# A change to a kernel

A Trainium2 kernel in Tile. Each change is traced through the code before it is run; then its result is given, and at the end why.

## The inputs

From the reference program:

~~~python
D_MODEL = 1024
BATCH = 1
SEQ = 512
DEPTH = 2
CHUNK = 64
Q_BLOCK = 128
A_WIDTH = D_MODEL // 2
CONV_WIDTH = 31
B_WIDTH = D_MODEL // 2
LRU_BLOCKS = 8
LRU_BLOCK_DIM = B_WIDTH // LRU_BLOCKS
LRU_CONV_WIDTH = 4
LRU_C = 8.0
IN_WIDTH = 2 * A_WIDTH + 2 * B_WIDTH
DIFF_HEADS = D_MODEL // 128
DIFF_HEAD_DIM = 64
DIFF_V_DIM = 2 * DIFF_HEAD_DIM
QK_WIDTH = DIFF_HEADS * 2 * DIFF_HEAD_DIM
V_WIDTH = DIFF_HEADS * DIFF_V_DIM
ROPE_THETA = 10000.0
D_FF = ((8 * D_MODEL // 3 + 255) // 256) * 256
LN_EPS = 1e-5
DN_ALPHA = (2 * DEPTH) ** 0.25
DN_BETA = (8 * DEPTH) ** -0.25
N_EVEN = (DEPTH + 1) // 2
N_ODD = DEPTH // 2
NEG_INF = -1e30
HEAD_DIM = 64
H_SB = 4
H_FOX = 4
H_MLA = 4
H_DIL = 4
N_HEADS_OUT = H_SB + H_FOX + H_MLA + H_DIL
D_MIX = N_HEADS_OUT * HEAD_DIM
MLA_Q_LORA = 256
MLA_KV_LORA = 128
MLA_NOPE = 64
MLA_ROPE = 32
MLA_V = HEAD_DIM
DIL_BRANCHES = ((128, 1), (512, 4), (2048, 16))
N_BR = len(DIL_BRANCHES)
N_SB = 3 * H_SB * HEAD_DIM
N_GROUPS = 4
TOP_K = 2
def setup_inputs(seed=0):
    out = dict(first_inputs(seed))
    for name, value in second_inputs(seed + 1).items():
        if name != "x":
            out[name + "_2"] = value
    return out
def setup_inputs(seed=0):
    import zlib
    import numpy as np
    out = dict(_drawn_inputs(seed))
    spreads = {}
    factors = {'even_b_in': 3.58,
     'even_conv_b': 4.077,
     'even_cnorm_g': 5.371,
     'even_cnorm_b': 6.999,
     'even_lru_conv_b': 3.647,
     'even_b_a': 42.303,
     'even_b_x': 33.098,
     'odd_subln_g': 5.683,
     'b_forget_2': 8.0,
     'g_cq_2': 8.0,
     'g_ckv_2': 5.064,
     'g_head_2': 3.994,
     'b_group_2': 23.966,
     'b_expert_2': 8.0}
    for name, (base, spread) in spreads.items():
        noise = np.random.default_rng([zlib.crc32(name.encode()), seed]).standard_normal(out[name].shape)
        drawn = base * np.exp(spread * noise) if base else spread * noise
        out[name] = __import__('jax').numpy.asarray(drawn.astype(out[name].dtype))
    for name, factor in factors.items():
        out[name] = (out[name] * factor).astype(out[name].dtype)
    return out
~~~

## The kernel

This version passes the check below. Parts that the changes do not touch are left out, as marked.

~~~python
import math
from types import SimpleNamespace
from functools import partial
from itertools import cycle
from contextlib import ExitStack, contextmanager, nullcontext
import numpy as np
import concourse.bass as bass
import concourse.tile as tile
from concourse import mybir
from concourse._compat import with_exitstack
F32 = mybir.dt.float32
F32R = mybir.dt.float32r
BF16 = mybir.dt.bfloat16
I32 = mybir.dt.int32
AF = mybir.ActivationFunctionType
ALU = mybir.AluOpType
AX = mybir.AxisListType.X
PSUM = bass.MemoryType.PSUM
DRAM = bass.MemoryType.DRAM
P = 128
T = 512
NT = T // P
D = 1024
KD = D // P
DFF = 2816
ALPHA = math.sqrt(2.0)
LN_EPS = 1e-5
LAMBDA_INIT = 0.8 - 0.6 * math.exp(-0.3)
NEG = -1e30
NE = 16
DE = 512
MAXB = NE + 7
SUREB = 8
FG = (7, 7, 8)
# ... lines 35 to 54 left out
_CF = {}
def _consts():
    parts = []
    at = 0
    def add(name, a):
        nonlocal at
        a = np.asarray(a, np.float32).reshape(P, -1)
        _CF[name] = (at, a.shape[1])
        at += a.shape[1]
        parts.append(a)
# ... lines 65 to 79 left out
    add("iota", np.tile(f[None, :], (P, 1)))
# ... lines 81 to 83 left out
    add("some", np.tile(128.0 * np.arange(4)[None, :] + 0.5, (P, 1)))
# ... lines 85 to 101 left out
    return np.concatenate(parts, axis=1)
CONSTS = _consts()
class _Net:
    def __init__(self, ctx, tc, a, out):
# ... lines 106 to 113 left out
        self.psum = pool("psum", space=PSUM)
        self.n = 0
        self.xT = [self.keep.tile([P, KD, T], F32R, name=f"xT{i}") for i in range(2)]
        self.xs = [self.keep.tile([P, D], F32, name=f"x{i}") for i in range(NT)]
        self.lg = self.keep.tile([P, NT, 20], F32, name="lg")
        self.gates = self.keep.tile([P, 3, NT], F32, name="gates")
        self.raws, self.parts = [], []
# ... lines 121 to 130 left out
        nc.vector.tensor_copy(self.identb, self.c("ident"))
        self.ident = self.c("ident")
# ... lines 133 to 140 left out
    def load_masks(self):
        nc = self.nc
        nf, nm = _CF["masks"]
        self.cb = self.const.tile([P, nm], BF16, name="cb")
        with self.tc.tile_pool(name="init", bufs=1) as pool:
            raw = pool.tile([P, nm // 2], F32, name="rawc")
            for h in range(2):
                cs = slice(h * nm // 2, (h + 1) * nm // 2)
                nc.scalar.dma_start(raw, self.a["consts"][:, nf + cs.start:nf + cs.stop])
                nc.vector.tensor_copy(self.cb[:, cs], raw)
    def c(self, name):
        o, n = _CF[name]
        return self.cf[:, o:o + n]
# ... lines 154 to 160 left out
    def uid(self, s):
        self.n += 1
        return f"{s}_{self.n}"
    def banks(self, **bufs):
        free = iter(range(8))
        self.bank = {tag: cycle([next(free) for _ in range(n)]) for tag, n in bufs.items()}
    def ps(self, tag):
        return self.psum.tile([P, T], F32, tag=f"bank{next(self.bank[tag])}", name=self.uid(tag))
    def sm(self, shape, dtype=F32, tag=None, bufs=None):
        tag = tag or "sm" + "x".join(map(str, shape)) + str(dtype)[-4:]
        return self.small.tile(shape, dtype, tag=tag, name=self.uid("sm"), bufs=bufs)
    def split(self, hi, lo, x, eng=None):
        ins = self.nc.scalar.activation(hi, x, AF.Copy)
        self.last_lo = (eng or self.nc.vector).tensor_sub(lo, x, hi)
        return ins
# ... lines 176 to 179 left out
    def ring_tiles(self, pool, raws, parts):
        self.raws = self.raws + [pool.tile([P, 2048], F32, name=self.uid("raw")) for _ in range(raws)]
        self.parts = self.parts + [tuple(pool.tile([P, 2048], F32R, name=self.uid("wpart")) for _ in range(2))
                                   for _ in range(parts)]
        self.at = [0, 0]
    @contextmanager
    def ring_order(self, order, pool=None):
        parts = self.parts
        more = [tuple(pool.tile([P, 2048], F32R, name=self.uid("wmore")) for _ in range(2))] if pool else []
        self.parts, self.at[1] = [(parts + more)[n] for n in order], 0
        yield
        self.parts, self.at[1] = parts, 0
    def after_norm(self, wait=True):
        return self.tc.issue_after(self.ln_end.ins) if wait and self.ln_end else nullcontext()
    def weights(self, ap, kk, meanwhile=None, wait=False, pieces=1):
# ... lines 195 to 199 left out
        for i in range(pieces):
            cs = slice(i * n // pieces, (i + 1) * n // pieces)
# ... lines 202 to 209 left out
        mm = self.nc.tensor.matmul
        mm(out, lhsT=ls[0], rhs=rs[0], start=start, stop=False)
        mm(out, lhsT=ls[0], rhs=rs[1], start=False, stop=False)
        mm(out, lhsT=ls[1], rhs=rs[0], start=False, stop=stop)
    def stationary(self, w, xT, cols, ps=None, toks=slice(0, T)):
        ps = self.ps("mm") if ps is None else ps
# ... lines 216 to 227 left out
    def first_group(self, items, xT, rows):
        turn0, turn1, gain = self.late_ln(rows, on_pool=True)
        with self.tc.manual_schedule(engines={self.nc.tensor.engine}):
# ... lines 231 to 233 left out
    def project(self, hT, chunks, kts, scale, tile_major):
        nc = self.nc
        for half in range(2):
            cs = slice(half * T, half * T + T)
# ... lines 238 to 242 left out
            last = half == 1 and tile_major
            order = [(w, i) for i in range(NT) for w in ws] if last else [(w, i) for w in ws for i in range(NT)]
            for (w, k0, kk), i in order:
                if ps[i] is None:
                    ps[i] = self.ps("mm")
                for k in range(kk):
                    self.mm3(ps[i], [h[:, k0 + k, i * P:(i + 1) * P] for h in hT], [t[:, k] for t in w],
                             k0 + k == 0, k0 + k == kts - 1)
                if k0 + kk == kts:
                    nc.vector.scalar_tensor_tensor(self.xs[i][:, cs], self.xs[i][:, cs], scale, ps[i],
                                                   op0=ALU.mult, op1=ALU.add)
                    if last:
                        yield i,
    def project_half(self, hT, half, chunk, scale, k0):
        w, n = self.weights(*chunk), chunk[1]
        for i in range(NT):
            x, ps = self.xs[i][:, half * T:half * T + T], self.ps("mm")
            for k in range(n):
                self.mm3(ps, [h[:, k0 + k, i * P:(i + 1) * P] for h in hT], [t[:, k] for t in w], k == 0, k == n - 1)
            self.nc.vector.scalar_tensor_tensor(x, x, scale, ps, op0=ALU.mult, op1=ALU.add)
    def project_tiles(self, hT, chunks, scale):
        ws = [self.weights(*c) for c in chunks]
        for i in range(NT):
            for half in range(2):
                x, ps, n = self.xs[i][:, half * T:half * T + T], self.ps("mm"), chunks[half][1]
                for k in range(n):
                    self.mm3(ps, [h[:, k, i * P:(i + 1) * P] for h in hT], [t[:, k] for t in ws[half]], k == 0, k == n - 1)
                self.nc.vector.scalar_tensor_tensor(x, x, scale, ps, op0=ALU.mult, op1=ALU.add)
            yield i,
    def ln_rows(self, li, t):
        self.nc.sync.dma_start(t, self.a["rows"][li:li + 1].to_broadcast([P, 2, D]))
# ... lines 274 to 284 stand in the diff
        nc.vector.tensor_scalar(rs, mv[:, 1:2], eps, None, op0=ALU.add)
        self.rsqrt(rs, 1)
        nc.vector.scalar_tensor_tensor(nm, mv[:, 0:1], -1.0, rs, op0=ALU.mult, op1=ALU.mult)
# ... lines 288 to 298 stand in the diff
        for h in range(2):
            ps = self.ps(bank)
            for f in range(4):
                nc.tensor.transpose(ps[:, f * P:(f + 1) * P], self.xs[i][:, (4 * h + f) * P:(4 * h + f + 1) * P],
                                    self.ident)
            for f in range(4):
                n, fs = 4 * h + f, slice(f * P, (f + 1) * P)
                g, b = self.col("ln_g", 8 * li + n), self.col("ln_b", 8 * li + n)
                if h:
                    nc.scalar.activation(bufs[h][:, fs], ps[:, fs], AF.Identity, bias=b, scale=g)
                else:
# ... lines 310 to 320 stand in the diff
        nc = self.nc
        mm = nc.tensor.matmul
        gb = self.ln_rows(li, self.raws[1].rearrange("p (a d) -> p a d", a=2))
        turned, stats = {}, {}
        def turn(i, h):
            ps, buf = self.ps("s"), self.grab()
            for f in range(4):
                fs = slice((4 * h + f) * P, (4 * h + f + 1) * P)
                nc.tensor.transpose(ps[:, f * P:(f + 1) * P], self.xs[i][:, fs], self.ident)
            if h:
                nc.scalar.activation(buf, ps, AF.Copy)
            else:
                nc.vector.tensor_copy(buf, ps)
            turned[i, h] = buf
        def logits(i):
            z = self.ps("o")[:, :20]
            for k in range(KD):
                mm(z, lhsT=turned[i, k // 4][:, k % 4 * P:(k % 4 + 1) * P], rhs=self.route_w[:, k, :20],
                   start=k == 0, stop=k == KD - 1)
            self.drop(turned[i, 0], turned[i, 1])
            rs, nm = stats[i]
            t = self.lg[:, i]
            nc.vector.scalar_tensor_tensor(t, self.route_sum[:, :20], nm, self.route_sum[:, 20:], op0=ALU.mult, op1=ALU.add)
            nc.vector.scalar_tensor_tensor(t, z, rs, t, op0=ALU.mult, op1=ALU.add)
        def norm(i):
            x = self.xs[i]
            rs, nm = stats[i]
            nc.scalar.activation(x, x, AF.Identity, bias=nm, scale=rs)
            nc.gpsimd.tensor_mul(x, x, gb[0])
            with self.tc.issue_after(self.last_rsqrt.ins):
                nc.gpsimd.tensor_add(x, x, gb[1])
        for i in range(NT):
            fs = steps(i)
            n = len(fs) // 2
            for f in fs[:n]:
                f()
            if i:
                turn(i - 1, 1)
            for f in fs[n:]:
                f()
# ... lines 361 to 367 stand in the diff
        logits(NT - 1)
        norm(NT - 1)
    def late_ln(self, buf, bank="s", on_pool=False):
        def turn(i):
            self.ln_turned(NT - 2 + i, self.late_li, [buf[:, i, :T], buf[:, i, T:]], bank)
            self.ln_end = self.last_lo
            self.hold = i == 0
        def gain():
            g, b = self.ln_rows(self.late_li, buf)
            eng = self.nc.gpsimd if on_pool else self.nc.vector
            with self.tc.issue_after((self.last_rsqrt if on_pool else self.ln_end).ins):
                for x in self.xs:
# ... lines 380 to 400 stand in the diff
        for h in range(2):
            self.split(self.xT[0][:, 2 * g + h], self.xT[1][:, 2 * g + h], x[:, h * T:(h + 1) * T])
    def load_x(self):
        for i in range(NT):
            self.nc.scalar.dma_start(self.xs[i], self.a["xtok"][:, i * D:(i + 1) * D])
    def ffn(self, l, li):
        nc, tc, a, xT = self.nc, self.tc, self.a, self.xT
        with tc.tile_pool(name=f"ffn{l}", bufs=1) as pool, self.ring_order(((0, 1, 2, 3), (2, 3, 0, 1))[l], pool):
            rows = pool.tile([P, 2, D], F32, name=self.uid("rows"))
            m0 = 0
            for g, n in enumerate(FG):
                hT = [pool.tile([P, n, T], F32R, tag=f"h{i}", name=self.uid("h")) for i in range(2)]
                m = 0
                while m < n:
                    first = g == 0 and m == 0
                    step = 2 if first else 1
                    items = []
                    for j in range(step):
                        w = self.weights(a["gu"][l, m0 + m + j], KD, wait=not first, pieces=1 + first)
                        items += [(w, slice(0, P)), (w, slice(P, 2 * P))]
                    ps = self.first_group(items, xT, rows) if first else self.stationary_group(items, xT)
                    for j in range(step):
                        s = pool.tile([P, T], F32, tag="silu", name=self.uid("silu"), bufs=2)
                        nc.scalar.activation(s, ps[2 * j], AF.Silu)
                        nc.vector.tensor_mul(s, s, ps[2 * j + 1])
                        self.split(hT[0][:, m + j], hT[1][:, m + j], s)
                    m += step
                chunks = []
                for half in range(2):
                    src = a["down"][l, g, half]
                    cs, k = [], 0
                    while k < n:
                        kk = min(4, n - k)
                        cs.append((src[:, k * T:(k + kk) * T], kk))
                        k += kk
                    chunks.append(cs)
                last = g == len(FG) - 1
                gen = self.project(hT, chunks, n, ALPHA if g == 0 else 1.0, last)
                if last:
                    self.finish_ln(gen, li, [rows[:, n // 2, n % 2 * T:n % 2 * T + T] for n in range(4)])
                else:
                    for _ in gen:
                        pass
                m0 += n
    def conv_lru(self, li):
        nc, tc, a, xT = self.nc, self.tc, self.a, self.xT
        with tc.tile_pool(name="l0", bufs=1) as pool:
# ... lines 448 to 482 left out
        nc.scalar.activation(sg, pg, AF.Sigmoid, bias=self.col("b_in", 4 + j))
# ... lines 484 to 490 left out
        ps = self.ps("to"[j % 2])
# ... lines 492 to 505 left out
        nc.scalar.activation(e, ab, AF.Exp, scale=-1.0)
# ... lines 507 to 566 left out
    def conv_norm(self, pool, r, yT, meanwhile):
        nc = self.nc
        acc, rs, v, w = r.cv, r.aa[0], r.aa[1], r.aa[2]
# ... lines 570 to 583 left out
        nc.vector.tensor_scalar(v, pv, LN_EPS, None, op0=ALU.add)
        nc.scalar.activation(rs, v, AF.Ln)
        nc.scalar.activation(rs, rs, AF.Exp, scale=-0.5)
# ... lines 587 to 594 left out
    def diff_attention(self, li):
        nc, tc, a, xT = self.nc, self.tc, self.a, self.xT
        with tc.tile_pool(name="l1", bufs=1) as pool, self.ring_order((2, 3, 0, 1), pool):
# ... lines 598 to 603 left out
            with tc.manual_schedule(engines={nc.tensor.engine}):
# ... lines 605 to 620 left out
                turned = lambda hs: sum((self.diff_turned(heads[h], h, gcol) for h in hs), [])
# ... lines 622 to 624 left out
                last = lambda i: self.out_add(xT, range(4, 8), (14, 15), 0, 1.0, False, [i])
# ... lines 626 to 633 left out
        nc.vector.tensor_reduce(s, pr, axis=AX, op=ALU.add)
# ... lines 635 to 640 left out
        ps = {}
# ... lines 642 to 644 left out
                ps[j] = self.ps("mm")
# ... lines 646 to 653 left out
        ps = {}
# ... lines 655 to 657 left out
                ps[0] = self.ps("mm")
# ... lines 659 to 670 left out
    def diff_head(self, h, qk, v, nlam):
        nc = self.nc
        mm = nc.tensor.matmul
        r = SimpleNamespace()
        def scores(i):
# ... lines 676 to 680 left out
            mx, nm, pm = self.sm([P, 2]), self.sm([P, 2]), []
# ... lines 682 to 724 left out
    def diff_turned(self, r, h, gcol):
        def f():
            pt = self.ps("t")
# ... lines 728 to 739 left out
        nc.scalar.activation(hi, ps, AF.Copy, scale=g)
        nc.vector.scalar_tensor_tensor(lo, ps, g, hi, op0=ALU.mult, op1=ALU.subtract)
    def weave(self, *lists):
        at = []
# ... lines 744 to 748 left out
        for _, _, _, f in sorted(at, key=lambda x: x[:3]):
# ... lines 750 to 761 left out
        for _ in range(4):
# ... lines 763 to 769 left out
    def done(self, n):
# ... lines 771 to 773 left out
        def half(h):
            raw = self.chunk_raw[n]
            m = raw.shape[-1]
            cs = slice(h * m // 2, (h + 1) * m // 2)
# ... lines 778 to 791 left out
    def mixing(self, l, li):
        nc, tc, a, xT = self.nc, self.tc, self.a, self.xT
        small = self.small
        with tc.tile_pool(name=f"mix{l}", bufs=1) as pool, tc.tile_pool(name=f"mixs{l}", bufs=4) as self.small:
# ... lines 796 to 810 left out
            with tc.manual_schedule(engines={tc.nc.tensor.engine}):
# ... lines 812 to 844 left out
                more = [f for i in (2, 3) for f in add((4, 5), 0, i)]
# ... lines 846 to 854 left out
        ps = {}
# ... lines 856 to 910 left out
    def exp_rows(self, s, nm, scale, n):
# ... lines 912 to 914 left out
        nc.vector.tensor_reduce(mx, r, axis=AX, op=ALU.max)
# ... lines 916 to 918 left out
        for j in range(n):
            cs = slice(j * (w // n), (j + 1) * (w // n))
            nc.scalar.activation(p[:, cs], s[:, cs], AF.Exp, bias=nm[:, j:j + 1], scale=scale)
        return p
    def transposed(self, p, n):
        nc = self.nc
        pt = self.ps("t")
        for c in range(n):
            nc.tensor.transpose(pt[:, c * P:(c + 1) * P], p[:, c * P:(c + 1) * P], self.ident)
        at = self.grab()
# ... lines 929 to 932 left out
        p, at, steps = {}, {}, []
        def s(n):
            p[n] = scores(*units[n])
        def t(n):
            at[n] = self.transposed(*p.pop(n))
# ... lines 938 to 946 left out
    def dilated(self, br, sec):
        nc = self.nc
        mm = nc.tensor.matmul
# ... lines 950 to 958 left out
        def end(h):
# ... lines 960 to 963 left out
        def scores(h):
            q, k = begin(h)
            s = self.ps("s")
            for i in range(NT):
                cs = slice(i * P, (i + 1) * P)
# ... lines 969 to 978 left out
        def scores2(h, i2):
            q, k = begin(h)
            s = self.ps("s")
            for i in (2 * i2, 2 * i2 + 1):
                c0 = (i % 2) * 256
                qs = q[:, i * P:(i + 1) * P]
# ... lines 985 to 1019 left out
    def merge_branches(self, ds):
# ... lines 1021 to 1023 left out
        def weights():
            nm = self.sm([P, NT, 4])
# ... lines 1026 to 1040 left out
        def add(b):
            o = v(b)[:, :, :, :64]
            nc.vector.tensor_mul(o, o, r.e[:, b].unsqueeze(3).to_broadcast([P, NT, 4, 64]))
            if b:
                nc.vector.tensor_add(v(0)[:, :, :, :64], v(0)[:, :, :, :64], o)
# ... lines 1046 to 1063 left out
        nc.vector.tensor_reduce(ss, sq, axis=AX, op=ALU.add)
# ... lines 1065 to 1075 left out
    def heads_transposed(self, l, g, att, oT):
        nc = self.nc
        def f(kt):
            pt = self.ps("t")
# ... lines 1080 to 1087 left out
    def out_add(self, oT, kts, ids, k0, scale, last, tiles=range(NT)):
        ps = {}
# ... lines 1090 to 1092 left out
                ps[0] = self.ps("mm")
# ... lines 1094 to 1104 left out
        ps = {}
# ... lines 1106 to 1110 left out
                ps[i] = self.ps("mm")
# ... lines 1112 to 1139 left out
    def mla_heads(self, l, mla):
# ... lines 1141 to 1143 left out
        def normed(f):
# ... lines 1145 to 1149 left out
            pt = self.ps("t")
# ... lines 1151 to 1158 left out
        def project(i):
            cs = slice(i * P, (i + 1) * P)
# ... lines 1161 to 1172 left out
        def turned(i):
            for b, dst in zip(qkt[i], (r.qT, r.kT)):
                pt = self.ps("t")
# ... lines 1176 to 1199 left out
    def forget_row(self, l, mla):
        nc = self.nc
        pt = self.ps("t")
        for i in range(NT):
            nc.tensor.transpose(pt[:4, i * P:(i + 1) * P], mla.mt[i][:, 416:420], self.ident)
        bufs = [self.grab() for _ in range(3)]
# ... lines 1206 to 1209 left out
        nc.scalar.activation(e, e, AF.Exp, scale=-1.0)
        nc.scalar.activation(e, e, AF.Ln, bias=1.0)
# ... lines 1212 to 1225 left out
        mm = nc.tensor.matmul
# ... lines 1227 to 1254 left out
    def stick_breaking(self, sec):
        nc = self.nc
        mm = nc.tensor.matmul
# ... lines 1258 to 1260 left out
        def scores(u):
# ... lines 1262 to 1265 left out
            s = ss[u] = self.ps("st"[u % 2])
# ... lines 1267 to 1269 left out
            nc.scalar.activation(e[:, :n], e[:, :n], AF.Exp, scale=-1.0)
            nc.scalar.activation(e[:, :n], e[:, :n], AF.Ln, bias=1.0)
# ... lines 1272 to 1298 left out
                self.vs.append(sec.v)
            self.head_norm(o[:, :256].rearrange("p (i c) -> p i c", i=NT), None, r.o4[:, :, h])
        skew = 2
        for u in range(len(units) + skew + 1):
            if u < len(units):
                n = NT - units[u][1]
                r.steps.append((0.21 * n, partial(scores, u)))
            if 0 <= u - skew < len(units):
                n = NT - units[u - skew][1]
                r.steps.append((0.21 * n * (n + 1) / 2, partial(sums, u - skew)))
            if 0 <= u - skew - 1 and units[u - skew - 1][1] == 0:
                r.steps.append((0.7, partial(values, units[u - skew - 1][0])))
        return r
    def moe(self, l, li, last):
        nc, tc = self.nc, self.tc
# ... lines 1314 to 1320 stand in the diff
            more = [self.pool.tile([P, D], F32, name=self.uid("raw")) for _ in range(6)]
            self.halves += halves[2:] + more + halves[:2]
            tile_ = lambda shape, dt, name: self.pool.tile(shape, dt, name=self.uid(name))
            self.gT, self.hT = ([tile_([P, k, P], F32R, name) for _ in range(2)] for k, name in ((KD, "gT"), (4, "hT")))
            self.h, self.y = tile_([P, T], F32, "hm"), tile_([P, D], F32, "ym")
            with tc.tile_pool(name=f"route{l}", bufs=1) as rp:
                self.route(rp)
            free = self.xT
            for c in range(2):
                self.parts.append([t[:, 4 * c:4 * c + 4].rearrange("p k n -> p (k n)") for t in free])
            with tc.tile_pool(name=f"last{l}", bufs=1) as rp:
                self.last_rows = rp.tile([P, 2, D], F32, name="rows") if last else None
                self.moe_blocks(li)
# ... lines 1334 to 1349 stand in the diff
        w = self.a[m][self.l, 0:1, c] if e is None else self.a[m][self.l, bass.ds(e, 1), c]
        n = q % 2 * D
        self.nc.sync.dma_start(self.halves[q], w[:, :, n:n + D].rearrange("e p n -> (e p) n"))
    def moe_split(self, q, eng=None):
        n = q % 2 * D
        self.split(*[t[:, n:n + D] for t in self.parts[q // 2]], self.halves[q], eng)
    def moe_part(self, i, k):
        return [t[:, k * T:(k + 1) * T] for t in self.parts[i]]
    def on_sync(self, name, b):
        o = {"expert": 0, "after": MAXB + 1, "fetch": 3 * MAXB + 3}[name] + b
        return self.nc.sync.value_load(self.tab[0:1, o:o + 1], min_val=0, max_val=NE - 1)
    def moe_turns(self, b):
        o = 2 * MAXB + 2 + b
        e = mybir.EngineType
        return (self.nc.values_load(self.tab[0:1, o:o + 1], engines=(e.Activation, e.DVE), min_val=0, max_val=1),
# ... lines 1365 to 1378 stand in the diff
        with tc.manual_schedule():
# ... lines 1380 to 1442 stand in the diff
        nc.scalar.activation(h, p1, AF.Silu)
# ... lines 1444 to 1495 stand in the diff
        t = lambda shape, dt=F32, pool=pool: pool.tile([P] + list(shape), dt, name=self.uid("rt"))
        bc = lambda x, n, shape: x.unsqueeze(n).to_broadcast([P] + list(shape))
        mm = nc.tensor.matmul
        counts = t([9, NE], BF16)
        v.memset(counts, 0.0)
        with self.tc.manual_schedule(engines={nc.sync.engine}):
            for i, qs in enumerate(((), (2, 3), (4, 5), range(6, 12))):
                nc.sync.dma_start(self.xd[i * P:(i + 1) * P, :], self.xs[i])
                for q in qs:
                    self.moe_fetch(q)
        lg = self.lg.rearrange("p i (r c) -> p (i r) c", c=4)
        fw = bc(self.c("firstw"), 1, [20, 4])
        def first_max(x):
            m, q, mark = t([20]), t([20]), t([20, 4])
            v.tensor_reduce(m, x, axis=AX, op=ALU.max)
            v.tensor_tensor(mark, x, bc(m, 2, [20, 4]), op=ALU.is_equal)
            v.tensor_mul(mark, mark, fw)
            v.tensor_reduce(q, mark, axis=AX, op=ALU.max)
            v.tensor_tensor(mark, mark, bc(q, 2, [20, 4]), op=ALU.is_equal)
# ... lines 1515 to 1522 left out
        m2, _, place = first_max(rest)
# ... lines 1524 to 1526 left out
        before = self.ps("mm")[:, :80]
# ... lines 1528 to 1530 left out
        before = before.rearrange("p (i e) -> p i e", e=NE)
# ... lines 1532 to 1535 left out
        v.tensor_reduce(d, ds, axis=AX, op=ALU.add)
        nc.scalar.activation(ge, ge, AF.Exp)
        last = nc.scalar.activation(d, d, AF.Exp)
        with self.tc.issue_after(last.ins):
            nc.scalar.preload_act_table_set("silu_and_others")
        r0, first = t([NT]), self.y[:, :T].rearrange("p (i s) -> p i s", i=NT)
        with self.tc.manual_schedule(engines={v.engine, nc.tensor.engine}):
            v.tensor_scalar(r0, counts[:, 4:8, 0], -float(T), float(T), op0=ALU.mult, op1=ALU.add)
            v.tensor_add(r0, r0, before[:, :NT, 0])
            v.tensor_tensor(first, bc(self.c("iota"), 1, [NT, P]), bc(r0, 2, [NT, P]), op=ALU.is_equal)
# ... lines 1546 to 1552 left out
            split = [tokens(0)]
            nb, end, one, st = (t([NE]) for _ in range(4))
            v.memset(one, 1.0)
            cmp = t([NE, 4])
            v.tensor_tensor(cmp, bc(before[:, NT], 2, [NE, 4]), bc(self.c("some"), 1, [NE, 4]), op=ALU.is_ge)
# ... lines 1558 to 1575 left out
            v.tensor_tensor(B, bc(bs, 2, [8, MAXB]), bc(self.c("iota")[:, :MAXB], 1, [8, MAXB]), op=ALU.is_equal)
# ... lines 1577 to 1580 left out
                v.tensor_tensor(L[:, c], bc(self.c("iota"), 1, [4, P]), bc(rk[:, c], 2, [4, P]), op=ALU.is_equal)
            pi = self.ps("mm")
# ... lines 1583 to 1587 left out
            gs, s, gates = t([NT]), t([NT]), self.gates
# ... lines 1589 to 1609 left out
            v.tensor_scalar(ch, self.c("iota")[:, :MAXB], 1.0, blocks, op0=ALU.add, op1=ALU.is_equal)
# ... lines 1611 to 1616 left out
            v.tensor_scalar(self.last_tok, self.c("some"), -1.0, tok, op0=ALU.mult, op1=ALU.add)
            v.tensor_scalar(bs, bs, 1.0, blocks, op0=ALU.add, op1=ALU.is_equal)
            v.tensor_mul(bs, bs, gates[:, :2].rearrange("p c i -> p (c i)"))
            v.tensor_add(gates[:, 2], bs[:, :NT], bs[:, NT:])
        nc.gpsimd.memset(self.y, 0.0)
        nc.gpsimd.indirect_dma_start(out=self.yd, in_=self.y, in_offset=None, bounds_check=2 * T - 1, oob_is_err=False,
                                     out_offset=bass.IndirectOffsetOnAxis(ap=at, axis=0))
    def moe_first(self, l, li):
# ... lines 1625 to 1630 left out
        for n, name in enumerate(("ln_g", "ln_b")):
            o, w = _COLS[name] + 8 * li, self.route_w[:, :, 20 * n:20 * n + 20]
            nc.sync.dma_start(w, self.a["w_route"][l].rearrange("p (k e) -> p k e", k=KD))
            nc.vector.tensor_mul(w, w, self.cols[:, o:o + KD].unsqueeze(2).to_broadcast([P, KD, 20]))
        ps = self.ps("o")[:, :40]
# ... lines 1636 to 1639 left out
        self.halves = [self.raws[0][:, n * D:(n + 1) * D] for n in range(2)]
# ... lines 1641 to 1643 left out
    def route_table(self, t, bc, nb, end, one, st, meanwhile):
        v = self.nc.vector
        nz, cz = t([NE]), t([NE])
        v.tensor_scalar(nz, nb, 0.5, None, op0=ALU.is_ge)
        v.tensor_tensor_scan(cz, one, nz, 0.0, op0=ALU.mult, op1=ALU.add)
        n1 = MAXB + 1
        cmp, eb, self.tab = self.y[:, T:T + n1 * NE].rearrange("p (a b) -> p a b", b=NE), t([4, n1]), t([4 * n1 + 1], I32, self.pool)
        row = bc(self.c("iota")[:, :n1], 2, [n1, NE])
        started = t([n1])
        v.tensor_tensor(cmp, bc(end, 1, [n1, NE]), row, op=ALU.is_le)
        v.tensor_reduce(eb[:, 0], cmp, axis=AX, op=ALU.add)
        v.tensor_tensor(cmp, bc(st, 1, [n1, NE]), row, op=ALU.is_le)
        v.tensor_mul(cmp, cmp, bc(nz, 1, [n1, NE]))
        v.tensor_reduce(started, cmp, axis=AX, op=ALU.add)
        meanwhile()
        v.tensor_tensor(cmp, bc(cz, 1, [n1, NE]), bc(started, 2, [n1, NE]), op=ALU.is_le)
        v.tensor_reduce(eb[:, 1], cmp, axis=AX, op=ALU.add)
        v.tensor_tensor(eb[:, 2, :MAXB], eb[:, 0, 1:], eb[:, 0, :MAXB], op=ALU.not_equal)
        v.tensor_scalar(cmp[:, :MAXB, 0], self.c("iota")[:, 1:n1], end[:, NE - 1:], None, op0=ALU.is_lt)
        v.tensor_mul(eb[:, 2, :MAXB], eb[:, 2, :MAXB], cmp[:, :MAXB, 0])
        v.scalar_tensor_tensor(eb[:, 3, :MAXB], eb[:, 1, 1:], NE - 0.5, eb[:, 2, :MAXB], op0=ALU.is_lt, op1=ALU.mult)
        v.tensor_scalar(eb[:, :2], eb[:, :2], NE - 1.0, None, op0=ALU.min)
        v.tensor_copy(self.tab[:, :2 * n1], eb[:, :2].rearrange("p a b -> p (a b)"))
# ... lines 1667 to 1677 stand in the diff
    usual = dict(mm=4, s=2, t=1, o=1)
    def part(k, f, banks=usual):
        if True:
            n.banks(**banks)
            f()
            if stop == k:
                [f() for f in n.late_ln(n.ring.tile([P, 2, D], F32, name="rows"))]
    n.late_ln, late = lambda *x, **k: 3 * [lambda *x: setattr(n, 'hold', False)], n.late_ln
    if stop is not None and stop > 100:
        l = 0
        if stop > 101:
            for g in range(4):
                n.load_xT(g)
            n.load_x()
            n.load_constants()
            n.load_masks()
            n.last_act = n.split(n.parts[0][0][:, :1], n.parts[0][1][:, :1], n.xs[0][:, 1:2])
        steps = {101: lambda: n.conv_lru(0), 102: lambda: n.ffn(0, 1), 103: lambda: n.diff_attention(2),
                 104: lambda: n.mixing(0, 4), 105: lambda: (n.mixing(0, 4), n.banks(**usual), n.moe(0, 5, False))}
        stop -= 200
        part(None, steps[stop + 200], {-95: MIX, -96: MIX, -97: DIFF}.get(stop, usual))
        n.late_ln = late
        n.banks(**usual)
        if stop != -96:
            [f() for f in n.late_ln(n.raws[0].rearrange("p (a d) -> p a d", a=2))]
        for i in range(NT):
            tc.nc.sync.dma_start(out[i * P:(i + 1) * P, :], n.xs[i])
# ... lines 1705 to 1719 left out
def _layout(i):
# ... lines 1721 to 1724 left out
    o["xtok"] = x.reshape(NT, P, D).transpose(1, 0, 2).reshape(P, NT * D)
# ... lines 1726 to 1757 left out
    order = np.concatenate([np.arange(256 * g, 256 * g + 256) for g in (3, 0, 2, 1)])
# ... lines 1759 to 1768 left out
    def put(name, v, at=0):
# ... lines 1770 to 1810 left out
~~~

## The check

Each version is built for the chip and then run in the instruction-level simulator with its race detector on. The run must end, and the outputs must be finite and agree with the reference within bounds. A version can fail by a data race, a semaphore race, a deadlock, NaN or inf, wrong values, a read of memory that it has not written, or a refusal by the build. The simulator fills memory that was never written with NaN and refuses most reads of bytes that still belong to an earlier tile. Tile gives a tile its slot at its first write; tiles of one tag take their slots in the order in which the code first writes them, while other ready work may be reordered; a deadlock over slots is found when the kernel is built. The race detector takes semaphore waits and drains, with what follows from them, as order. Queue order serves between TensorE's matmuls and transposes, except in the row-tile case below; on another engine it does not order a compute instruction's write after an earlier compute instruction's read, whatever the distance. It also counts as data races, when nothing orders them, two engines on one PSUM bank and 32-partition quadrant, reads included; two matmuls from different row tiles of one tiling mode into one bank and quadrant; and two Pool instructions in which different Q7 cores both read or both write the same 16 partitions, the cores being counted from each operand's start partition. A wait on an engine's compute instruction covers its earlier compute instructions. Most reads of SBUF or PSUM bytes last written under another tensor's name are refused, padding included.

## Change 1, to the kernel above

~~~diff
--- before.py
+++ after.py
@@ -274,11 +274,12 @@
         return t[:, 0], t[:, 1]
     def rsqrt(self, v, n):
         self.last_rsqrt = self.nc.gpsimd.tensor_tensor(v, v, self.half[:, :n], op=ALU.pow)
-    def ln_scale(self, src, eps):
-        nc = self.nc
-        st = self.sm([P, 2, 6])
-        for h in range(2):
-            nc.vector.bn_stats(st[:, h], src[h])
+    def ln_scale(self, i, eps, st=None):
+        nc = self.nc
+        if st is None:
+            st = self.sm([P, 2, 6])
+            for h, x in enumerate(self.x_halves(i)):
+                nc.vector.bn_stats(st[:, h], x)
         mv = self.sm([P, 2])
         nc.vector.bn_aggr(mv, st)
         rs, nm = self.sm([P, 1]), self.sm([P, 1])
@@ -288,11 +289,9 @@
         return rs, nm
     def x_halves(self, i):
         return [self.xs[i][:, h * T:(h + 1) * T] for h in range(2)]
-    def ln_norm(self, i, eps, src=None):
-        x = self.x_halves(i)
-        rs, nm = self.ln_scale(src or x, eps)
-        for o, s in zip(x, src) if src else [(self.xs[i], self.xs[i])]:
-            self.nc.scalar.activation(o, s, AF.Identity, bias=nm, scale=rs)
+    def ln_norm(self, i, eps, st=None):
+        rs, nm = self.ln_scale(i, eps, st)
+        self.nc.scalar.activation(self.xs[i], self.xs[i], AF.Identity, bias=nm, scale=rs)
     def ln_turned(self, i, li, bufs, bank="s"):
         nc = self.nc
         xT = self.xT
@@ -310,11 +309,11 @@
                     nc.vector.tensor_scalar(bufs[h][:, fs], ps[:, fs], g, b, op0=ALU.mult, op1=ALU.add)
             o = [t[:, 4 * h:4 * h + 4, i * P:(i + 1) * P] for t in xT]
             self.last_act = self.split(o[0], o[1], bufs[h].rearrange("p (f t) -> p f t", f=4))
-    def finish_ln(self, gen, li, bufs, eps=LN_EPS):
+    def finish_ln(self, gen, li, bufs, eps=LN_EPS, stats=None):
         self.late_li = li
         with self.tc.manual_schedule(engines={self.nc.tensor.engine}):
-            for i, *src in gen:
-                self.ln_norm(i, eps, *src)
+            for i, in gen:
+                self.ln_norm(i, eps, stats and stats[:, i])
                 if 1 <= i < NT - 1:
                     self.ln_turned(i - 1, li, bufs[2 * i - 2:2 * i])
     def route_norm(self, l, li, steps):
@@ -361,7 +360,7 @@
             if i:
                 logits(i - 1)
             turn(i, 0)
-            stats[i] = self.ln_scale(self.x_halves(i), LN_EPS)
+            stats[i] = self.ln_scale(i, LN_EPS)
             if i:
                 norm(i - 1)
         turn(NT - 1, 1)
@@ -380,21 +379,18 @@
                     eng.tensor_mul(x, x, g)
                     eng.tensor_add(x, x, b)
         return [partial(turn, i) for i in range(2)] + [gain]
-    def last_ln(self, gen, g, b, eps):
-        nc = self.nc
-        def finish(i):
-            for cs in [slice(0, D)] if i < 2 else [slice(0, T), slice(T, D)]:
-                x = self.xs[i][:, cs]
-                nc.vector.tensor_mul(x, x, g[:, cs])
-                (nc.vector if i % 2 else nc.gpsimd).tensor_add(x, x, b[:, cs])
-                nc.sync.dma_start(self.out[i * P:(i + 1) * P, cs], x)
+    def last_ln(self, g, b, eps):
+        nc = self.nc
         with self.tc.manual_schedule(engines={nc.tensor.engine, nc.gpsimd.engine, nc.vector.engine}):
-            for i, in gen:
-                self.ln_norm(i, eps)
-                if i != 1:
-                    finish(max(i - 1, 0))
-                if i == NT - 1:
-                    finish(i)
+            for i in range(NT):
+                self.ln_norm(i, eps, self.stats[:, i])
+            for i in range(NT):
+                eng = nc.vector if i % 2 else nc.gpsimd
+                for cs in [slice(0, D)] if i < 2 else [slice(0, T), slice(T, D)]:
+                    x = self.xs[i][:, cs]
+                    eng.tensor_mul(x, x, g[:, cs])
+                    eng.tensor_add(x, x, b[:, cs])
+                    nc.sync.dma_start(self.out[i * P:(i + 1) * P, cs], x)
     def load_xT(self, g):
         x = self.xs[g]
         self.nc.sync.dma_start(x, self.a["xT"][:, 2 * g * T:(2 * g + 2) * T])
@@ -1314,7 +1310,8 @@
         self.xd = self.dram.tile([T, D], F32, name=self.uid("xd"))
         self.yd = self.dram.tile([2 * T, D], F32, name=self.uid("yd"))
         with tc.tile_pool(name=f"moe{l}", bufs=1) as self.pool:
-            self.xg = [self.pool.tile([P, D], F32, name=self.uid("xg")) for _ in range(2)]
+            self.xg = self.pool.tile([P, D], F32, name=self.uid("xg"))
+            self.stats = self.pool.tile([P, NT, 2, 6], F32, name=self.uid("stats"))
             ring = self.raws, self.parts
             self.ring_tiles(self.pool, 1, 1)
             halves = [r[:, n * D:(n + 1) * D] for r in self.raws[1:] for n in range(2)]
@@ -1334,16 +1331,11 @@
         self.raws, self.parts = ring
         with tc.tile_pool(name=f"combine{l}", bufs=1) as pool:
             eps = LN_EPS / ALPHA ** 2
+            self.banks(mm=4, s=4)
             if last:
-                self.last_ln(self.combine(), self.last_rows[:, 0], self.last_rows[:, 1], eps)
+                self.last_ln(self.last_rows[:, 0], self.last_rows[:, 1], eps)
             else:
-                self.finish_ln(self.combine(), li, [pool.tile([P, T], F32, name=self.uid("turn")) for _ in range(4)], eps)
-    def combine(self):
-        self.bank["s"] = cycle((0, 1, 2, 3))
-        for i in range(NT):
-            for x, y in zip(self.x_halves(i), self.ym[i]):
-                self.nc.vector.scalar_tensor_tensor(x, y, self.gates[:, 2, i:i + 1], x, op0=ALU.mult, op1=ALU.add)
-            yield i,
+                self.finish_ln(((i,) for i in range(NT)), li, [pool.tile([P, T], F32, name=self.uid("turn")) for _ in range(4)], eps, self.stats)
     CHUNKS = [(m, c) for m in ("w1", "w3", "w2") for c in range(2)]
     def moe_fetch(self, q, e=None):
         m, c = self.CHUNKS[q // 2]
@@ -1365,14 +1357,14 @@
                 self.on_sync("fetch", b))
     def moe_gather(self, b):
         if b < MAXB:
-            self.nc.gpsimd.indirect_dma_start(out=self.xg[b % 2], out_offset=None, in_=self.xd,
+            self.nc.gpsimd.indirect_dma_start(out=self.xg, out_offset=None, in_=self.xd,
                                               in_offset=bass.IndirectOffsetOnAxis(ap=self.gidx[:, b:b + 1], axis=0))
-    def moe_turned(self, b):
+    def moe_turned(self):
         for h in range(2):
             ps = self.ps("s")
             for f in range(4):
                 self.nc.tensor.transpose(ps[:, f * P:(f + 1) * P],
-                                         self.xg[b % 2][:, (4 * h + f) * P:(4 * h + f + 1) * P], self.ident)
+                                         self.xg[:, (4 * h + f) * P:(4 * h + f + 1) * P], self.ident)
             yield ps.rearrange("p (f t) -> p f t", f=4)
     def moe_blocks(self, li):
         nc, tc = self.nc, self.tc
@@ -1380,63 +1372,107 @@
             e = self.on_sync("after", 0)
             for q in range(4):
                 self.moe_fetch(q, e)
-            for b in range(MAXB - 1):
+            for b in range(SUREB):
                 if b == 1:
                     if self.last_rows is not None:
                         self.ln_rows(li, self.last_rows)
-                    nblk = nc.values_load(self.tab[0:1, 4 * MAXB + 4:], min_val=SUREB, max_val=MAXB)
-                with (tc.If(nblk > b + 1) if b + 1 >= SUREB else nullcontext()):
-                    self.moe_block(b)
-            self.moe_block(None)
+                    self.nblk = nc.values_load(self.tab[0:1, 4 * MAXB + 4:], min_val=SUREB, max_val=MAXB)
+                self.moe_block(b)
     def moe_block(self, b):
         nc, tc = self.nc, self.tc
-        last = b is None
-        if last:
-            e = mybir.EngineType
-            was, fetch_was = nc.values_load(self.last_turn[0:1, :], engines=(e.Activation, e.DVE), min_val=0, max_val=1), None
-        else:
-            self.moe_gather(b + 2)
-            was, fetch_was = self.moe_turns(b - 1) if b else (None, None)
-        def replace(qs, at=b, turn=was, fetch=fetch_was):
-            with (tc.If(turn > 0) if at != 0 else tc.issue_after(self.routed.ins)):
+        was, fetch_was = self.moe_turns(b - 1) if b else (None, None)
+        will = None, None
+        def replace(qs, at=b, turn=was, fetch=fetch_was, more=True):
+            with (tc.If(turn > 0) if at else tc.issue_after(self.routed.ins)):
                 for q in qs:
-                    if at != 0 or q > 5:
+                    if at or q > 5:
                         self.moe_split(q)
-            if not last:
+            if more and at < MAXB - 1:
                 with (tc.If(fetch > 0) if at else nullcontext()):
                     e = self.on_sync("after", at)
                     for q in qs:
                         self.moe_fetch(q, e)
         def replace_first(qs):
-            replace(qs, b + 1, *will)
-        p1, p3, py = self.ps("mm"), [self.ps("mm"), self.ps("o")], [self.ps("mm") for _ in range(2)]
+            if b + 1 < MAXB:
+                replace(qs, b + 1, *will)
+        p1, p3 = self.ps("mm"), [self.ps("mm"), self.ps("o")]
         h, hT, y, gT = self.h, self.hT, self.y, self.gT
         cs = [slice(0, 256), slice(256, T)]
-        pt = self.ps("t")
         def up(p, i, k, cols=slice(0, T)):
             self.mm3(p[:, cols], [t[:, k] for t in gT], [w[:, cols] for w in self.moe_part(i + k // 4, k % 4)],
                      k == 0, k == KD - 1)
         def turn(n):
-            for f in (2 * n, 2 * n + 1):
-                nc.tensor.transpose(pt[:, f * P:(f + 1) * P], h[:, f * P:(f + 1) * P], self.ident)
-        def parts(n):
-            self.split(hT[0][:, 2 * n:2 * n + 2], hT[1][:, 2 * n:2 * n + 2],
-                       pt[:, cs[n]].rearrange("p (f t) -> p f t", f=2))
-        def down(c, n):
+            ps = self.ps("t")[:, :256]
+            for f in range(2):
+                nc.tensor.transpose(ps[:, f * P:(f + 1) * P], h[:, (2 * n + f) * P:(2 * n + f + 1) * P], self.ident)
+            self.split(hT[0][:, 2 * n:2 * n + 2], hT[1][:, 2 * n:2 * n + 2], ps.rearrange("p (f t) -> p f t", f=2))
+        def down(py, c, n):
             for k in (2 * n, 2 * n + 1):
                 self.mm3(py[c], [t[:, k] for t in hT], self.moe_part(4 + c, k), k == 0, k == 3)
         def gate(n):
             nc.vector.tensor_mul(h[:, cs[n]], h[:, cs[n]], p3[n][:, cs[n]])
-        def add(*ns):
-            for n in ns:
-                i, c = divmod(n, 2)
-                nc.vector.scalar_tensor_tensor(self.xs[i], self.halves[n], self.gates[:, c, i:i + 1], self.xs[i],
-                                               op0=ALU.mult, op1=ALU.add)
+        def usual():
+            turned = list(self.moe_turned())
+            self.moe_gather(b + 2)
+            py = [self.ps("mm") for _ in range(2)]
+            down(py, 0, 0)
+            turn(1)
+            replace([11])
+            for n, ps in enumerate(turned):
+                self.split(*[t[:, 4 * n:4 * n + 4] for t in gT], ps)
+            down(py, 1, 0)
+            for c in range(2):
+                down(py, c, 1)
+                nc.scalar.activation(y[:, c * T:(c + 1) * T], py[c], AF.Copy)
+                if c == 0:
+                    replace_first([2, 3])
+            nc.gpsimd.indirect_dma_start(out=self.yd, in_=y, in_offset=None, bounds_check=2 * T - 1, oob_is_err=False,
+                                         out_offset=bass.IndirectOffsetOnAxis(ap=self.sidx[:, b:b + 1], axis=0))
+        def add(n):
+            (i, c), r = divmod(n, 2), self.halves[n]
+            x, g = self.xs[i], self.gates[:, c, i:i + 1]
+            if n in (1, 3, 5):
+                nc.scalar.activation(r, r, AF.Copy, scale=g)
+                nc.gpsimd.tensor_add(x, x, r)
+            else:
+                nc.vector.scalar_tensor_tensor(x, r, g, x, op0=ALU.mult, op1=ALU.add)
+        def last():
+            py = [self.ps("mm") for _ in range(2)]
+            down(py, 0, 0)
+            turn(1)
+            replace([11], more=False)
+            S = self.moe_part(0, 0)[0].rearrange("p (i t) -> p i t", i=NT)
+            for i in range(NT):
+                nc.vector.tensor_scalar(S[:, i], self.c("iota"), self.last_tok[:, i:i + 1], None, op0=ALU.is_equal)
+            for n in range(5):
+                add(n)
+            down(py, 1, 0)
+            order = self.bank["mm"]
+            self.bank["mm"] = cycle((4, 5, 6, 7, 0, 1, 2, 3))
+            ps = [[self.ps("mm") for _ in range(2)] for _ in range(NT)]
+            self.bank["mm"] = order
+            y = [t.rearrange("p (c k) t -> p c (k t)", c=2) for t in gT]
+            for c in range(2):
+                down(py, c, 1)
+                self.split(y[0][:, c], y[1][:, c], py[c])
+            for c in range(2):
+                for i in range(NT):
+                    for n in range(2):
+                        nc.tensor.matmul(ps[i][c], lhsT=S[:, i], rhs=y[n][:, c], start=n == 0, stop=n == 1)
+            add(5)
+            for i in range(NT):
+                for n, (x, p) in enumerate(zip(self.x_halves(i), ps[i])):
+                    nc.vector.scalar_tensor_tensor(x, p, self.gates[:, 2, i:i + 1], x, op0=ALU.mult, op1=ALU.add)
+                for n, x in enumerate(self.x_halves(i)):
+                    nc.vector.bn_stats(self.stats[:, i, n], x)
+                if i in (0, 1):
+                    add(6 + i)
         replace(range(4, 8))
-        if last:
-            for n in range(8):
-                i, c = divmod(n, 2)
-                nc.sync.dma_start(self.halves[n], self.yd[c * T + i * P:c * T + (i + 1) * P, :])
+        if b >= SUREB - 1:
+            with tc.If(self.nblk < b + 2):
+                for n in range(8):
+                    i, c = divmod(n, 2)
+                    nc.sync.dma_start(self.halves[n], self.yd[c * T + i * P:c * T + (i + 1) * P, :])
         for k in range(KD):
             up(p1, 0, k)
         replace([8])
@@ -1444,52 +1480,25 @@
         for k in range(KD):
             up(p3[0], 2, k, cs[0])
         gate(0)
-        if last:
-            S = self.moe_part(0, 0)[0].rearrange("p (i t) -> p i t", i=NT)
-            for i in range(NT):
-                nc.vector.tensor_scalar(S[:, i], self.c("iota"), self.last_tok[:, i:i + 1], None, op0=ALU.is_equal)
-            add(0, 1)
-        else:
+        if b + 1 < MAXB:
             will = self.moe_turns(b)
-            replace_first([0, 1])
+        replace_first([0, 1])
         for k in range(KD):
             up(p3[1], 2, k, cs[1])
             if k == 5:
                 turn(0)
-                parts(0)
         gate(1)
         replace([10, 9])
-        if last:
-            add(2, 3)
-        turned = [] if last else list(self.moe_turned(b + 1))
-        down(0, 0)
-        turn(1)
-        parts(1)
-        replace([11])
-        for n, ps in enumerate(turned):
-            self.split(*[t[:, 4 * n:4 * n + 4] for t in gT], ps)
-        down(1, 0)
-        if last:
-            add(4, 5)
-            self.bank["mm"] = cycle((4, 5, 6, 7, 0, 1, 2, 3))
-            self.ym = [[self.ps("mm") for _ in range(2)] for _ in range(NT)]
-            y = [t.rearrange("p (c k) t -> p c (k t)", c=2) for t in gT]
-            for c in range(2):
-                down(c, 1)
-                self.split(y[0][:, c], y[1][:, c], py[c])
-            for c in range(2):
-                for i in range(NT):
-                    for n in range(2):
-                        nc.tensor.matmul(self.ym[i][c], lhsT=S[:, i], rhs=y[n][:, c], start=n == 0, stop=n == 1)
-            add(6, 7)
-            return
-        for c in range(2):
-            down(c, 1)
-            nc.scalar.activation(y[:, c * T:(c + 1) * T], py[c], AF.Copy)
-            if c == 0:
-                replace_first([2, 3])
-        nc.gpsimd.indirect_dma_start(out=self.yd, in_=y, in_offset=None, bounds_check=2 * T - 1, oob_is_err=False,
-                                     out_offset=bass.IndirectOffsetOnAxis(ap=self.sidx[:, b:b + 1], axis=0))
+        if b < SUREB - 1:
+            usual()
+        elif b == MAXB - 1:
+            last()
+        else:
+            with tc.If(self.nblk > b + 1) as more:
+                usual()
+                self.moe_block(b + 1)
+            with more.Else():
+                last()
     def route(self, pool):
         nc = self.nc
         v = nc.vector
@@ -1667,11 +1676,6 @@
         for r in (2, 3):
             v.tensor_copy(self.tab[:, r * n1:(r + 1) * n1 - 1], eb[:, r, :MAXB])
         v.tensor_copy(self.tab[:, 4 * n1:], end[:, NE - 1:])
-        v.tensor_scalar(started[:, :MAXB], self.c("iota")[:, :MAXB], 2.0, end[:, NE - 1:], op0=ALU.add, op1=ALU.is_equal)
-        v.tensor_mul(started[:, :MAXB], started[:, :MAXB], eb[:, 2, :MAXB])
-        v.tensor_reduce(nz[:, :1], started[:, :MAXB], axis=AX, op=ALU.add)
-        self.last_turn = t([1], I32, self.pool)
-        v.tensor_copy(self.last_turn, nz[:, :1])
 @with_exitstack
 def tile_net(ctx: ExitStack, tc: tile.TileContext, a: dict, out: bass.AP, stop=None):
     n = _Net(ctx, tc, a, out)
~~~

### Trace

1. Hunks in order.
 - `ln_scale(i, eps, st=None)`: statistics may arrive ready made; otherwise the `sm` tile `[P, 2, 6]`.
 - `ln_norm`: one activation over `self.xs[i]`; the `src` form is gone.
 - `finish_ln`: `for i, in gen`, with `stats[:, i]`.
 - `route_norm`: new call form.
 - `last_ln`: no generator; four norms, then mul, add and store per tile.
 - `moe`: one `xg` `[P, D]` instead of two; new `stats` `[P, NT, 2, 6]`; `self.banks(mm=4, s=4)` before the closing norm; `combine` gone.
 - `moe_gather`, `moe_turned`: single `xg`.
 - `moe_blocks`: blocks 0 to 7 straight; `self.nblk` read at b == 1.
 - `moe_block`: a nested chain of `If`/`Else`; the last block (`last()`) is copied at every depth; loads of `halves[n]` under `If(self.nblk < b + 2)`; bank cycles advanced at trace time in both branches.
 - `route_table`: `last_turn` gone.

2. Control flow. MAXB = 23, SUREB = 8. For b = 0..6, `b < SUREB - 1` gives `usual()`. For b = 7, the else branch traces `tc.If(self.nblk > 8)` with `usual()` and `moe_block(8)`, and `Else` with `last()`. Recursion goes to b = 22, where `b == MAXB - 1` calls `last()`. With nblk = 8, block 7 is last; with nblk = 23, block 22 is. So one `last()` executes on every path. The condition for loading `halves` is `nblk < b + 2`, which is nblk <= b + 1, exactly the Else condition. At b = 22 it is nblk < 24, true always. Consistent.

3. Old block count. Before, b ran to MAXB - 2 = 21 under `nblk > b + 1`, and the last block ran after the loop. With nblk = 8 the old loop ran b = 0..6 and then the last one: eight blocks. Same count now.

4. Gather. Does one `xg` carry the right block? Block b's `usual` runs `moe_turned()`, which transposes `xg` as block b+1, then `moe_gather(b + 2)` overwrites it. In the old order `moe_gather(b + 2)` came first into `xg[b % 2]`, while the turn read `xg[(b + 1) % 2]`. What gathers blocks 0 and 1 lies in lines left out (in `route`). The callers are the question: the signature changed from `moe_turned(b)` to `moe_turned()`. If an omitted line called `moe_turned(0)`, it would raise; the task says the omitted parts are untouched by the changes, and no such caller is printed, so nothing can be concluded. If both gathers precede the turn of block 0, the data would be wrong; this too depends on lines left out (1546 to 1616). The verdict does not rest on them.

5. Gather bounds. `moe_gather` skips b >= MAXB: at b = 21, b + 2 = 23 is skipped, and the turn reads block 22, gathered in block 20. At b = 22 nothing gathers. At b = 7, block 9 is gathered even if nblk = 9; `gidx` has a column for it, as before.

6. `gT` ownership. In `usual`, `split` writes `gT` after all `up` matmuls of block b, which have read it. In `last()`, y is `t.rearrange("p (c k) t -> p c (k t)", c=2)` over `gT` `[P, 8, 128]`, giving `[P, 2, 512]`; written after the ups. Fine, and same tile name.

7. Banks. At trace time `usual` banks are mm=0..3, s=4,5, t=6, o=7. Per block: p1 and p3[0] take two mm, py two more, four in all, so the mm cycle returns to the start each block provided it started aligned. In block 7 of the If branch: p1, p3[0], py = banks a, a+1, a+2, a+3; after `usual` the phase is a. Recursion inside leaves the phase after block 22's `last`: p1, p3[0], py: again a. Then Else of block 21: `last()` draws py = the cycle at phase a, whereas p1 and p3[0] of that block hold a and a+1. So in the Else, py takes banks a and a+1, the banks of this block's p1 and p3[0]. Is that a conflict?

8. Liveness there. p1 was read by Silu into h before. p3[0] was read by `gate(0)`, before the If. p3[1] on `o` is read by `gate(1)`, also before. So at the If both mm banks are dead; a new tile in that slot is first written after release. p1's last access precedes. Good. With the depth ordering, each Else draws two, shifting the phase: Else of 21 moves a to a+2, Else of 20 from a+2 to a, and so on. Every choice hits dead or reusable banks.

9. Then in `last()`, `ps` takes the eight tiles on tags bank4,5,6,7,0,1,2,3. `py` sits on two of banks 0..3. First writes come in code order: ps[0][0] is bank 4, ps[0][1] bank 5, ps[1][0] bank 6, ps[1][1] bank 7, ps[2][0] bank 0... The matmul loop is c outer, i inner: first writes ps[0][0] (4), ps[1][0] (6), ps[2][0] (0), ps[3][0] (2), then 5, 7, 1, 3. All py reads (`split` of py[c]) come before the matmul loop. No wait cycle: py releases at the splits. Bank 6 is the `t` tile of `turn(1)`, released by its split; bank 7 (`o`) is p3[1], released by `gate(1)`. Good.

10. Are tile releases across branches sound? The tile of tag bank0 first written in the If branch and another in the Else branch share slots; Tile treats `If` blocks as units, which manual scheduling keeps in order here. The scheduler follows the traced order here, and Tile gives every semaphore itself. The 16 levels of nesting may cost registers: `will` and `was` values are held per level. Each `moe_turns(b)` loads three values; `will` of block b is used as turn and fetch in `replace_first`, then `moe_block(b + 1)` loads `moe_turns(b)` again. After recursion the Else branch uses none of `will`, since `last()` calls only `replace([11], more=False)`, which uses `was`, the value loaded at that level before the If. So, read in text order, one register on Activation and DVE per level would remain live across the nest: `was` of blocks 7 to 21 through Else, plus nblk. About 16 live registers; the limit is not stated in the Trainium skill, and allocation by liveness follows branches, where `was` of an outer level is dead along the taken If path but textually later. On control flow, a level's `was` is not live within its If branch, as Else is reached only by the other edge.

11. `replace` indices. `replace([11], more=False)` splits half 11 under turn. `halves` 0..7 are loaded with `yd` before `up(p1)`: after `replace(range(4, 8))` split 4..7. Were halves 0..3 split earlier by `replace_first` of the previous block? Yes, [0,1] and [2,3] there. But those `replace_first` fetched weights into 0..3 with `at = b`; the loads overwrite them afterwards, tracked. In the last block, `replace_first([0, 1])` now runs before the branch! For b = 7 with nblk = 8: `will = moe_turns(7)`, then `replace(qs=[0,1], at=8, turn=will[0])`: under `If(turn > 0)` it splits halves 0 and 1, which hold `yd` rows, into part 0, and refetches under `fetch > 0`.

12. Is turn zero there? `eb[2]` is `not_equal(eb0[b+1], eb0[b])` times `iota[1:n1] < end[NE-1]`. At b = nblk - 1, iota[b + 1] = nblk, and nblk < end = nblk is false, so the flag is 0. `eb[3]` is `is_lt … mult eb[2]`, so fetch is 0 too. Block 7's replace_first is skipped at runtime, and halves 0, 1 stay. Good. `replace([8])`, `[10, 9]` use `was` and fetch into 8..11 only. Those fetches are unneeded in the last block and are skipped there, the fetch flag being 0.

13. Part 0 use. S writes `moe_part(0, 0)[0]`, i.e. parts[0] hi, columns 0..511, after the ups of w1. Good. In F32R written by tensor_scalar: as before.

14. `yd` visibility. Loads of `yd` at block 7 follow block 6's indirect scatter, both through the DRAM tile, tracked. Earlier the same.

15. `add`. n = 1, 3, 5: ACT scales r in place, then Pool adds; others VectorE. xs[0] gets n = 0, 1, xs[1] 2, 3, xs[2] 4, 5, xs[3] 6, 7. `add(6 + i)` for i = 0, 1 comes before i = 3's use. add(5) before ps of tile 2. Every contribution lands before the statistics of its tile. `self.gates` is read as a column: ACT scale `[P,1]` legal. `gates[:, 2]` multiplies the last block's rows. Good.

16. `stats`: written by `bn_stats` in each `last()`, read by `bn_aggr` on `[P, 2, 6]`. One path writes all. `self.stats` lives in pool `moe{l}`; its reads lie after `self.raws, self.parts = ring`, in `combine{l}`. Indentation decides: `with tc.tile_pool(name=f"combine{l}"…)` sits at 8 spaces, as `with … self.pool:` does, so the `moe` pool is closed by then. Before, the data crossing this edge included `self.ym` in PSUM, `gates` in keep, and `last_rows`.

17. Did `last_rows` cross it? It was allocated in `last{l}`, closed before `combine`, and read in `last_ln` afterward; so such a read after a pool's close passed there, with no later tile writing those bytes. For `stats`, the non-last case allocates `turn` tiles, 4 × 2 KiB, in `combine{l}`, and these may sit where the `moe` pool began: xg at 4 KiB, then stats at 192 bytes. If the pool reuses the space, `turn` tiles 0..3 cover 8 KiB from the start of the old pool: xg, then stats.

18. Order of first writes: `ln_norm(0)`, `ln_norm(1)`, then `ln_turned(0)` writes bufs 0 and 1, `ln_norm(2)`, `ln_turned(1)` writes bufs 2 and 3, then `ln_norm(3)` reads `stats[:, 3]`. The third tile at 4096..6143 would cover stats at 4096..4287 before `ln_norm(3)`. But a tile takes a slot only when the bytes are released, and the release depends on all accessors of `stats`, including the `ln_norm(3)` read traced later. Either the slot waits (TensorE is manually ordered, Vector and Scalar are not, so `bn_aggr` of tile 3 may go ahead, and no cycle forms), or the pool's close is the release and the read is refused. For `last_rows` in `last_ln`, combine allocates nothing, so it does not settle this. Releases are generated per tile from all accessors, after tracing, which favours the former. The DVE path `ln_norm(3)` depends on nothing in bufs.

19. `banks(mm=4, s=4)`: s = banks 4..7, holding ps[0], ps[1] tiles, released earliest. Later sections reset banks. The turns of `finish_ln` use bank "s". Deadlock check: the transposes wait on releases by the combine adds, which precede. The next stage redefines banks through `part`.

20. `last_ln`: Vector, Pool and PE are in written order; norms 0..3 on Vector and Pool (pow), then mul and add. `g` and `b` in rows loaded at b == 1. Pool tensor_mul over SBUF is legal. No cycle: Pool pow of tile 3 precedes Pool's mul 0.

21. Manual scheduling in `moe_blocks` covers every engine. In `usual`, `moe_turned` precedes `down(py,0,0)`; `turn(1)` takes t, whose previous tile (`turn(0)`) has been split earlier. In `last`, ACT order: split in turn(1), If, add copies 1, 3, Silu-free; DVE waits on Pool's adds of the same xs; Pool waits on ACT. add(5)'s ACT copy comes after the y splits; DVE waits on ps only. No loop.

22. Weighing: the riskiest access is `stats` read after its pool closed, closed by Stage 0.5's releases depending on all accessors and by `last_rows` read likewise. Next are unseen `moe_turned` callers and nested branches. No certain fault was found; a pass is forecast, with build refusal or stale read as the remainder.

Verdict before the run: it passes the check (chance of passing: 66 in 100).

### Result

The version passed the check.

## Why change 1 passed

A near version deadlocked:

~~~text
DeadlockException: Deadlock detected!
Tile t_1276_13939 (needed by I-14091, InstMatmult from kernel.py::1407) is waiting for a slot of tag 'bank6' of pool 'psum' (bufs=1); all of that tag's slots are held by t_1268_13652.
If the tiles on a line above must be live at the same time, raise bufs= for their tag or give some of them another tag.
  line 1814, in kernel: with tile.TileContext(nc) as tc:
~~~

From that version to this one (the hunks that bear on the fault; 3 others are left out):

~~~diff
--- before.py
+++ after.py
@@ -1396,18 +1396,16 @@
             if b + 1 < MAXB:
                 replace(qs, b + 1, *will)
-        p1, p3, py = self.ps("mm"), [self.ps("mm"), self.ps("o")], [self.ps("mm") for _ in range(2)]
+        p1, p3 = self.ps("mm"), [self.ps("mm"), self.ps("o")]
         h, hT, y, gT = self.h, self.hT, self.y, self.gT
         cs = [slice(0, 256), slice(256, T)]
-        pt = self.ps("t")
         def up(p, i, k, cols=slice(0, T)):
             self.mm3(p[:, cols], [t[:, k] for t in gT], [w[:, cols] for w in self.moe_part(i + k // 4, k % 4)],
                      k == 0, k == KD - 1)
         def turn(n):
-            for f in (2 * n, 2 * n + 1):
-                nc.tensor.transpose(pt[:, f * P:(f + 1) * P], h[:, f * P:(f + 1) * P], self.ident)
-        def parts(n):
-            self.split(hT[0][:, 2 * n:2 * n + 2], hT[1][:, 2 * n:2 * n + 2],
-                       pt[:, cs[n]].rearrange("p (f t) -> p f t", f=2))
-        def down(c, n):
+            ps = self.ps("t")[:, :256]
+            for f in range(2):
+                nc.tensor.transpose(ps[:, f * P:(f + 1) * P], h[:, (2 * n + f) * P:(2 * n + f + 1) * P], self.ident)
+            self.split(hT[0][:, 2 * n:2 * n + 2], hT[1][:, 2 * n:2 * n + 2], ps.rearrange("p (f t) -> p f t", f=2))
+        def down(py, c, n):
             for k in (2 * n, 2 * n + 1):
                 self.mm3(py[c], [t[:, k] for t in hT], self.moe_part(4 + c, k), k == 0, k == 3)
@@ -1417,13 +1415,13 @@
             turned = list(self.moe_turned())
             self.moe_gather(b + 2)
-            down(0, 0)
+            py = [self.ps("mm") for _ in range(2)]
+            down(py, 0, 0)
             turn(1)
-            parts(1)
             replace([11])
             for n, ps in enumerate(turned):
                 self.split(*[t[:, 4 * n:4 * n + 4] for t in gT], ps)
-            down(1, 0)
+            down(py, 1, 0)
             for c in range(2):
-                down(c, 1)
+                down(py, c, 1)
                 nc.scalar.activation(y[:, c * T:(c + 1) * T], py[c], AF.Copy)
                 if c == 0:
@@ -1440,7 +1438,7 @@
                 nc.vector.scalar_tensor_tensor(x, r, g, x, op0=ALU.mult, op1=ALU.add)
         def last():
-            down(0, 0)
+            py = [self.ps("mm") for _ in range(2)]
+            down(py, 0, 0)
             turn(1)
-            parts(1)
             replace([11], more=False)
             S = self.moe_part(0, 0)[0].rearrange("p (i t) -> p i t", i=NT)
~~~

The fragile place is the recursion in `moe_block`. `self.moe_block(b + 1)` is traced inside `tc.If(self.nblk > b + 1)`, and the outer block's `last()` is traced afterwards in `Else`. A PSUM tile used in both branches stays live across the whole inner block.

In the near version `pt = self.ps("t")` was such a tile. `turn(0)` wrote it before the `If`, and `turn(1)` used it in `usual()` and again in `last()`. The banks give `t` one slot, bank6. The message says t_1276_13939 waits for bank6, held by t_1268_13652. The names differ by 8, the number of `self.ps` calls one block makes in that version, and line 1407 of that version, counted from the hunk header, is the transpose into `pt`, so the pair is the inner and outer `pt`. The inner block cannot get the bank until the outer `Else` is done, and that is traced after it.

This version draws `ps = self.ps("t")[:, :256]` inside `turn` and splits it there, and draws `py` inside each branch. `p1` and `p3` are finished by `gate(1)`, before the `If`. No per-block PSUM tile crosses the branch. A `py` shared across the branches would likely block its `mm` banks too.

The older kernel also had `pt` per block, but ran its blocks one after another, so each was finished before the next. The slot rule comes from the task statement and the message.

On a chip. No chip run of this version is shown, and a pass in the simulator leaves that open.

The trace in hindsight. Steps 8 and 9 decided it: 8 finds `p1` and `p3` dead at the `If`, 9 has bank 6 "released by its split". Neither asks which tile would be held by both branches across the inner block, so the main risk is closed only in part; step 22 ranks `stats` first instead.

Step 10, "The 16 levels of nesting", is false: the `If` stands for b = 7 to 21, 15 levels. Step 10, "a level's `was` is not live within its If branch", is false as well: `usual()` reads it there in `replace([11])`; it is dead only after that. Step 12, "fetch into 8..11 only", is loose: `[8]` and `[10, 9]` reach 8 to 10, and 11 has `more=False`. Step 21, "DVE waits on ps only", is false: the sum for tile 2 also waits for Pool's add in `add(5)`, though this makes no loop.

Step 4 rested on left-out lines, steps 10 and 18 on guesses about registers and pool release. The pass settles these for this build and simulator.

To carry over. When blocks become nested inside an `If` whose `Else` is traced after the inner block, list each tile written or read in both branches, or on both sides of the inner block, or outside the `If` and again in either branch, and check that the inner block needs no slot of its tag beyond those left free.
